# A change to a kernel

A Trainium2 kernel in raw Bass for eight cores. Each change is traced through the code before it is run; then its result is given, and at the end why.

## The inputs

From the reference program:

~~~python
D_MODEL = 1024
BATCH = 8
SEQ = 4096
DEPTH = 1
D_RNN = 1024
RNN_BLOCKS = 16
RNN_BLOCK_W = D_RNN // RNN_BLOCKS
CONV_W = 4
LRU_C = 8.0
N_Q_HEADS = 16
N_KV_HEADS = 4
GROUP = N_Q_HEADS // N_KV_HEADS
HEAD_DIM = 64
D_ATTN = N_Q_HEADS * HEAD_DIM
D_KV = N_KV_HEADS * HEAD_DIM
WINDOW = 128
BLOCK = 128
ALIBI_MAX_BIAS = 8.0
N_BRANCH = 2
EPS = 1e-6
SPLIT_SIZES = (D_RNN, D_RNN, D_ATTN, D_KV, D_KV, D_ATTN, N_BRANCH * D_MODEL)
D_IN = sum(SPLIT_SIZES)
SPLIT_POINTS = tuple(int(v) for v in np.cumsum(SPLIT_SIZES)[:-1])
def setup_inputs(seed: int = 0) -> dict:
    key = jax.random.key(seed)
    ks = jax.random.split(key, 16)
    f32 = jnp.float32
    x = jax.random.normal(ks[0], (BATCH, SEQ, D_MODEL), f32)
    pre_norm_g = 1.0 + 0.05 * jax.random.normal(ks[1], (DEPTH, D_MODEL), f32)
    w_in = jax.random.normal(ks[2], (DEPTH, D_MODEL, D_IN), f32) * D_MODEL ** -0.5
    b_gate = 0.01 * jax.random.normal(ks[3], (DEPTH, N_BRANCH * D_MODEL), f32)
    conv_w = jax.random.normal(ks[4], (DEPTH, CONV_W, D_RNN), f32) * CONV_W ** -0.5
    conv_b = 0.01 * jax.random.normal(ks[5], (DEPTH, D_RNN), f32)
    w_rg_a = jax.random.normal(ks[6], (DEPTH, RNN_BLOCKS, RNN_BLOCK_W, RNN_BLOCK_W), f32) * RNN_BLOCK_W ** -0.5
    b_rg_a = 0.01 * jax.random.normal(ks[7], (DEPTH, RNN_BLOCKS, RNN_BLOCK_W), f32)
    w_rg_x = jax.random.normal(ks[8], (DEPTH, RNN_BLOCKS, RNN_BLOCK_W, RNN_BLOCK_W), f32) * RNN_BLOCK_W ** -0.5
    b_rg_x = 0.01 * jax.random.normal(ks[9], (DEPTH, RNN_BLOCKS, RNN_BLOCK_W), f32)
    a0 = jax.random.uniform(ks[10], (DEPTH, D_RNN), f32, minval=0.9, maxval=0.999)
    a_base = a0 ** (1.0 / LRU_C)
    lru_lambda = jnp.log(a_base) - jnp.log1p(-a_base)
    attn_sinks = 0.5 * jax.random.normal(ks[11], (DEPTH, N_Q_HEADS), f32)
    w_rnn_out = jax.random.normal(ks[12], (DEPTH, D_RNN, D_MODEL), f32) * D_RNN ** -0.5
    w_attn_out = jax.random.normal(ks[13], (DEPTH, D_ATTN, D_MODEL), f32) * D_ATTN ** -0.5
    w_out = jax.random.normal(ks[14], (DEPTH, D_MODEL, D_MODEL), f32) * D_MODEL ** -0.5
    post_norm_g = 1.0 + 0.05 * jax.random.normal(ks[15], (DEPTH, D_MODEL), f32)
    return {"x": x, "pre_norm_g": pre_norm_g, "w_in": w_in, "b_gate": b_gate,
            "conv_w": conv_w, "conv_b": conv_b, "w_rg_a": w_rg_a, "b_rg_a": b_rg_a,
            "w_rg_x": w_rg_x, "b_rg_x": b_rg_x, "lru_lambda": lru_lambda,
            "attn_sinks": attn_sinks, "w_rnn_out": w_rnn_out, "w_attn_out": w_attn_out,
            "w_out": w_out, "post_norm_g": post_norm_g}
~~~

## The kernel

This version passes the check below. Parts that the changes do not touch are left out, as marked.

~~~python
import numpy as np
from contextlib import ExitStack
import concourse.bass as bass
import concourse.mybir as mybir
from concourse.bass_utils import run_bass_kernel_spmd
F32 = mybir.dt.float32
BF16 = mybir.dt.bfloat16
AF = mybir.ActivationFunctionType
ALU = mybir.AluOpType
D = 1024
T = 4096
TC = 512
NCH = T // TC
EPS = 1e-6
N_CORES = 8
NP = 38
NRING = 6
NEG = -1.0e30
PV_CW = 0
PV_CB = 32
PV_BA = 40
PV_BX = 48
PV_LAM = 56
PV_BG = 64
PV_QS = 80
PV_SINK = 88
PV_N = 104
SLOPES = [2.0 ** (-8.0 * (i + 1) / 16.0) for i in range(16)]
DC_HBA, DC_HBX, DC_HBG, DC_S, DC_HS, DC_NSINK = 0, 8, 16, 32, 40, 48
P_K, P_Q, P_V, P_RX, P_AG, P_RG, P_ML, P_MO, P_O = 0, 1, 5, 6, 10, 14, 18, 26, 34
SEMS = """setup_v setup_a identf ident tiles bank0 bank1 bank2 bank3 bank4 bank5
 ld_pv ld_gpre ld_gpost ld_dmask ld_wga ld_wgx
 ws0 ws1 ws2 ws3 ws4 ws5 xt0 xt1 xres0 xres1 st0 st1
 ssf rs1 rstf h
 xrh cst cv0 cva cvb_ cv cvb a e2 w hm u y hst tg ygr
 agt s_full stt ex rc snk yg kprev vprev
 mrg osq ssr ssr1 ssr2 ob""".split() + ["cast%d" % i for i in range(21)]
CASTS = [(0, 1), (1, 2), (2, 3), (5, 6), (6, 7), (10, 11), (11, 12), (14, 15), (7, 8), (3, 5), (15, 16), (8, 10), (16, 18), (12, 14), (18, 20),
         (26, 28), (20, 23), (28, 31), (23, 26), (31, 34), (34, 38)]
def cast_of(piece):
    for i, (p0, p1) in enumerate(CASTS):
        if p0 <= piece < p1:
            return i
def head(p, h, i):
    return 8 * p + 4 * (i // 2) + 2 * h + i % 2
def steps(nch):
    for tt in range(4):
        yield "Fs", 0, tt
    for tt in range(4):
        yield "Ft", 0, tt
    for n in range(nch + 1):
        cur, old, nxt = n < nch, n > 0, n + 1 < nch
        def merge(m):
            if old:
                yield "ML", n - 1, m
                yield "MO", n - 1, m
        def out(*ks):
            if old:
                for k in ks:
                    yield "O", n - 1, k
        def ahead(ph, *tts):
            if nxt:
                for tt in tts:
                    yield ph, n + 1, tt
        def rx(i):
            yield "RX", n, 2 * i
            yield "RX", n, 2 * i + 1
            yield "CV", n, 2 * i
            yield "CV", n, 2 * i + 1
        def gates(i):
            yield "CB", n, 2 * i
            yield "GA", n, 2 * i
            yield "CB", n, 2 * i + 1
            yield "GA", n, 2 * i + 1
        def rec(i):
            yield "RG", n, 2 * i
            yield "RS", n, i
            yield "RG", n, 2 * i + 1
            yield "RY", n, 2 * i
            yield "RY", n, 2 * i + 1
        if not cur:
            yield "T", n - 1, 14
            yield "T", n - 1, 15
            yield "ML", n - 1, 0
            yield "PV", n - 1, 7
            yield "ML", n - 1, 1
            yield "YT", n - 1, 7
            yield "MO", n - 1, 0
            yield "MO", n - 1, 1
            for m in range(2, 8):
                yield from merge(m)
            yield from out(*range(8))
            continue
        proj = {
            0: [("Q", n, 2), ("Q", n, 3)],
            1: [("V", n, 0), ("V", n, 1), *rx(0)],
            2: [("AG", n, 0), ("AG", n, 1), ("AG", n, 2), ("AG", n, 3), *gates(0)],
            3: [*merge(0), *rec(0)],
            4: [*merge(1), *rx(1)],
            5: [("Q", n, 4), ("Q", n, 5), *merge(2)],
            6: [*gates(1), ("Q", n, 6), ("Q", n, 7), *rec(1)],
            7: [*merge(3), *rx(2)],
            8: [*merge(4), *gates(2)],
            9: [*merge(5), *rec(2)],
            10: [("AG", n, 4), ("AG", n, 5), ("AG", n, 6), ("AG", n, 7)],
            11: [*rx(3), *merge(6)],
            12: [*gates(3), *merge(7), *ahead("Fs", 0, 1)],
            13: [*rec(3), *out(0, 1)],
            14: [*out(2), *ahead("Ft", 0, 1), *ahead("Fs", 2, 3), *out(3, 4)],
            15: [*out(5, 6), *ahead("Ft", 2, 3), *out(7)],
        }
        yield "K", n, 0
        yield "Q", n, 0
        yield "Q", n, 1
        yield "K", n, 1
        for k in range(16):
            u = k // 2
            prev = (n, u - 1) if u else (n - 1, 7)
            yield "S", n, k
            if prev[0] >= 0:
                if k % 2 == 0:
                    yield "T", prev[0], 2 * prev[1]
                    yield "T", prev[0], 2 * prev[1] + 1
                else:
                    yield "PV", prev[0], prev[1]
                    if u == 0:
                        yield "VP", n - 1, 0
            yield from proj[k]
            if prev[0] >= 0 and k % 2:
                yield "YT", prev[0], prev[1]
            if k == 7:
                yield "KP", n, 0
        yield "KP", n, 1
def ring_tiles(ph, ch, i):
    if ph == "GA":
        return [("ga", ch, i), ("gx", ch, i)]
    if ph == "ML":
        return [("ml", ch, 2 * i), ("ml", ch, 2 * i + 1)]
    if ph == "MO":
        return [("mo", ch, 2 * i), ("mo", ch, 2 * i + 1)]
    if ph in ("RX", "RG", "K", "Q", "V", "AG", "T", "PV", "YT", "O", "Ft"):
        return [(ph, ch, i)]
    return []
def pieces_of(ph, i):
    if ph == "RX":
        return [P_RX + i // 2]
    if ph == "RG":
        return [P_RG + i // 2]
    if ph == "K":
        return [P_K]
    if ph == "V":
        return [P_V]
    if ph == "Q":
        return [P_Q + i // 2]
    if ph == "AG":
        return [P_AG + i // 4 * 2, P_AG + i // 4 * 2 + 1]
    if ph == "ML":
        return [P_ML + i]
    if ph == "MO":
        return [P_MO + i]
    if ph == "O":
        return [P_O + i % 2 * 2, P_O + i % 2 * 2 + 1]
    return []
def build_program(nch=NCH):
    nc = bass.Bass("TRN2", target_bir_lowering=False)
    def inp(name, shape):
        return nc.dram_tensor(name, shape, F32, kind="ExternalInput").ap()
    x = inp("x", [T, D])
    wP = inp("wP", [NP, 128, 8, 256])
    wG = inp("wG", [2, 128, 8, 128])
    pvec = inp("pvec", [128, PV_N])
    gbc = inp("gbc", [2, 128, 1024])
    dmask_d = inp("dmask", [128, 2, 256])
    out = nc.dram_tensor("out", [T, D], F32, kind="ExternalOutput").ap()
    scr = nc.dram_tensor("scr", [NP, 128, 8, 256], BF16, kind="Internal").ap()
# ... lines 176 to 187 left out
    hb = [sb("hb%d" % i, [128, 1024], BF16) for i in range(2)]
    xres = [sb("xres%d" % i, [128, 1024], F32) for i in range(2)]
    ot = [sb("ot%d" % i, [128, 1024], F32) for i in range(2)]
    junk = sb("junk", [128, 512], BF16)
    hT = [sb("hT%d" % i, [128, 8, TC], BF16) for i in range(2)]
# ... lines 193 to 198 left out
    SC = [sb("SC%d" % i, [128, 4, 257], F32) for i in range(2)]
# ... lines 200 to 208 left out
    TG = [sb("TG%d" % i, [128, TC], F32) for i in range(2)]
# ... lines 210 to 215 left out
    rstf = sb("rstf", [128, 4], F32)
    sso = sb("sso", [128, 8], F32)
    nhalf = sb("nhalf", [128, 1], F32)
    nm = [sb("nm%d" % i, [128, 4], F32) for i in range(2)]
    den = [sb("den%d" % i, [128, 8], F32) for i in range(2)]
    rden = [sb("rden%d" % i, [128, 8], F32) for i in range(2)]
    BK = [nc.alloc_psum_tensor("bk%d" % i, [128, 512], F32) for i in range(6)]
    SB = [nc.alloc_psum_tensor("sbk%d" % i, [128, 512], F32) for i in range(2)]
    def P(H):
        return probs[H % 3]
    def PT(U):
        return PTb[U % 2]
    def M(n, k):
        return Mt[n % 2 * 2 + k][:]
    def A(n):
        return At[n % 2][:]
    def W(n):
        return Wt[n % 2][:]
    order = list(steps(nch))
    ring = {}
    for ph, ch, i in order:
        for key in ring_tiles(ph, ch, i):
            t = len(ring)
            ring[key] = (t, t % 6, t // 6)
    uses, use_of, last_tile = [], {}, []
    for ph, ch, i in order:
        for p in pieces_of(ph, i):
            if (ch, p) not in use_of:
                use_of[ch, p] = len(uses)
                uses.append(p)
                last_tile.append(0)
            last_tile[use_of[ch, p]] = ring[ring_tiles(ph, ch, i)[-1]][0]
    def bank(key):
        return BK[ring[key][1]]
    with ExitStack() as es:
        S = {name: es.enter_context(nc.semaphore("s_" + name)) for name in SEMS}
        block = es.enter_context(nc.Block())
        def freed(key):
            return S["bank%d" % ring[key][1]]
        def wait_room(e, key):
            t, b, k = ring[key]
            if k:
                e.wait_ge(S["bank%d" % b], k)
        def wait_tile(e, key):
            e.wait_ge(S["tiles"], ring[key][0] + 1)
        def wait_read(e, key):
            t, b, k = ring[key]
            e.wait_ge(S["bank%d" % b], k + 1)
        @block.sync
        def _(e):
            e.dma_start(out=pv[:], in_=pvec).then_inc(S["ld_pv"], 16)
            issued = 0
            def load_x(ch, tt):
                N = ch * 4 + tt
                if N >= 2:
                    e.wait_ge(S["h"], N - 1)
                e.dma_start(out=xt[N % 2][:], in_=x[N * 128:(N + 1) * 128, :]).then_inc(S["xt%d" % (N % 2)], 16)
            def load_res(ch, tt):
                N = ch * 4 + tt
                if N >= 2:
                    e.wait_ge(S["st%d" % (N % 2)], 16 * (N // 2))
                e.dma_start(out=xres[N % 2][:], in_=x[N * 128:(N + 1) * 128, :]).then_inc(S["xres%d" % (N % 2)], 16)
            for ph, ch, i in order:
                for p in pieces_of(ph, i):
                    while issued < min(use_of[ch, p] + NRING, len(uses)):
                        e.wait_ge(S["cast%d" % cast_of(uses[issued])], 16)
                        if issued >= NRING:
                            e.wait_ge(S["tiles"], last_tile[issued - NRING] + 1)
                        s = issued % NRING
                        e.dma_start(out=wring[s][:], in_=scr[uses[issued]]).then_inc(S["ws%d" % s], 16)
                        issued += 1
                if ph == "Fs" and ch == 0:
                    load_x(0, i)
                    if i == 0:
                        e.dma_start(out=gpre[:], in_=gbc[0]).then_inc(S["ld_gpre"], 16)
                    if i == 3:
                        e.dma_start(out=dmask[:], in_=dmask_d).then_inc(S["ld_dmask"], 16)
                        e.dma_start(out=gpost[:], in_=gbc[1]).then_inc(S["ld_gpost"], 16)
                elif ph == "S" and i == 9 and ch + 1 < nch:
                    load_x(ch + 1, 0)
                    load_x(ch + 1, 1)
                elif ph == "Fs" and ch and i < 2:
                    load_x(ch, i + 2)
                elif ph == "MO" and i == 4:
                    load_res(ch, 0)
                    load_res(ch, 1)
                elif ph == "O" and i % 2:
                    N = ch * 4 + i // 2
                    e.wait_ge(S["ob"], N + 1)
                    e.dma_start(out=out[N * 128:(N + 1) * 128, :], in_=xres[N % 2][:]).then_inc(S["st%d" % (N % 2)], 16)
                    if i // 2 < 2:
                        load_res(ch, i // 2 + 2)
            for s in range(2):
                e.wait_ge(S["st%d" % s], 16 * nch * 2)
        @block.tensor
        def _(e):
            def weights(ph, ch, i, j=0):
                k = use_of[ch, pieces_of(ph, i)[j]]
                e.wait_ge(S["ws%d" % (k % NRING)], 16 * (k // NRING + 1))
                return wring[k % NRING]
            def project(key, ws, j, rhs):
                wait_room(e, key)
                for d in range(8):
                    ins = e.matmul(bank(key)[:], lhsT=ws[:, d, j * 128:(j + 1) * 128], rhs=rhs[:, d, :], start=(d == 0), stop=(d == 7))
                ins.then_inc(S["tiles"], 1)
            def AG(ch, i):
                t0 = i % 4 * 128
                wait_room(e, ("AG", ch, i))
                for k in range(2):
                    ws = weights("AG", ch, i, k)
                    for d in range(8):
                        ins = e.matmul(bank(("AG", ch, i))[:, k * 256:(k + 1) * 256], lhsT=hT[ch % 2][:, d, t0:t0 + 128],
                                       rhs=ws[:, d, :], start=(d == 0), stop=(d == 7))
                ins.then_inc(S["tiles"], 1)
            def RX(ch, i):
                project(("RX", ch, i), weights("RX", ch, i), i % 2, hT[ch % 2])
            def RG(ch, i):
                project(("RG", ch, i), weights("RG", ch, i), i % 2, hT[ch % 2])
            def K(ch, i):
                if i == 0:
                    for tt in range(4):
                        wait_read(e, ("Ft", ch, tt))
                project(("K", ch, i), weights("K", ch, i), i, hT[ch % 2])
            def Q(ch, i):
                project(("Q", ch, i), weights("Q", ch, i), i % 2, hT[ch % 2])
            def V(ch, i):
                ws = weights("V", ch, i)
                wait_room(e, ("V", ch, i))
                for k in range(2):
                    t0 = (2 * i + k) * 128
                    for d in range(8):
                        ins = e.matmul(bank(("V", ch, i))[:, k * 256:(k + 1) * 256], lhsT=hT[ch % 2][:, d, t0:t0 + 128],
                                       rhs=ws[:, d, :], start=(d == 0), stop=(d == 7))
                ins.then_inc(S["tiles"], 1)
            def GA(ch, c):
                n = ch * 8 + c
                if n == 0:
                    e.wait_ge(S["ld_wga"], 16)
                    e.wait_ge(S["ld_wgx"], 16)
                e.wait_ge(S["cvb"], n + 1)
                wait_room(e, ("ga", ch, c))
                e.matmul(bank(("ga", ch, c))[:], lhsT=wga[:, c, :], rhs=cvb[n % 2][:], start=True, stop=True).then_inc(S["tiles"], 1)
                wait_room(e, ("gx", ch, c))
                e.matmul(bank(("gx", ch, c))[:], lhsT=wgx[:, c, :], rhs=cvb[n % 2][:], start=True, stop=True).then_inc(S["tiles"], 1)
            def Sc(ch, k):
                u, h = k // 2, k % 2
                p, b = u // 4, u % 4
                H = ch * 16 + k
                wait_read(e, ("Q", ch, 4 * p + 2 * h))
                wait_read(e, ("Q", ch, 4 * p + 2 * h + 1))
                wait_read(e, ("K", ch, p))
                for r in range(2):
                    if H:
                        e.wait_ge(S["stt"], 4 * (H - 1) + 2 * r + 2)
                    pr = slice(r * 64, (r + 1) * 64)
                    for jj in range(2):
                        ins = e.matmul(SB[r][:, jj * 256:(jj + 1) * 256], lhsT=qT[pr, 4 * p + 2 * h + jj, b * 128:(b + 1) * 128],
                                       rhs=kbuf[p][pr, b * 128:b * 128 + 256], start=True, stop=True)
                    ins.then_inc(S["s_full"], 1)
            def Tr(ch, k):
                H = ch * 16 + k
                e.wait_ge(S["ex"], 4 * (H + 1))
                wait_room(e, ("T", ch, k))
                bb = bank(("T", ch, k))[:].bitcast(BF16)
                for i in range(4):
                    for kb in range(2):
                        c0 = ((i // 2 * 2 + kb) * 2 + i % 2) * 128
                        ins = e.transpose(bb[:, c0:c0 + 128], P(H)[:, i, kb * 128:(kb + 1) * 128], ident[:])
                ins.then_inc(S["tiles"], 1)
# ... lines 385 to 400 left out
            def YT(ch, u):
                U = ch * 8 + u
                e.wait_ge(S["yg"], U + 1)
                wait_room(e, ("YT", ch, u))
                bb = bank(("YT", ch, u))[:].bitcast(BF16)
                for c in range(4):
                    ins = e.transpose(bb[:, c * 128:(c + 1) * 128], yg[U % 2][:, c * 128:(c + 1) * 128], ident[:])
                ins.then_inc(S["tiles"], 1)
            def ML(ch, m):
                ws = weights("ML", ch, m)
                project(("ml", ch, 2 * m), ws, 0, hT[ch % 2])
                project(("ml", ch, 2 * m + 1), ws, 1, hT[ch % 2])
            def MO(ch, m):
                ws = weights("MO", ch, m)
                if m == 0:
                    e.wait_ge(S["ygr"], ch * 8 + 8)
                project(("mo", ch, 2 * m), ws, 0, ygr[ch % 2])
                if m == 0:
                    for u in range(8):
                        wait_read(e, ("YT", ch, u))
                project(("mo", ch, 2 * m + 1), ws, 1, yga[ch % 2])
            def O(ch, k):
                tt, hf = k // 2, k % 2
                if k == 0:
                    e.wait_ge(S["mrg"], ch * 8 + 8)
                wait_room(e, ("O", ch, k))
                for j in range(2):
                    ws = weights("O", ch, k, j)
                    for m in range(8):
                        ins = e.matmul(bank(("O", ch, k))[:, j * 256:(j + 1) * 256], lhsT=mrg[:, m, tt * 128:(tt + 1) * 128],
                                       rhs=ws[:, m, :], start=(m == 0), stop=(m == 7))
                ins.then_inc(S["tiles"], 1)
            def Ft(ch, tt):
                N = ch * 4 + tt
                e.wait_ge(S["h"], N + 1)
                if N == 0:
                    e.wait_ge(S["ident"], 1)
                wait_room(e, ("Ft", ch, tt))
                bb = bank(("Ft", ch, tt))[:].bitcast(BF16)
                for d in range(8):
                    ins = e.transpose(bb[:, d * 128:(d + 1) * 128], hb[N % 2][:, d * 128:(d + 1) * 128], ident[:])
                ins.then_inc(S["tiles"], 1)
            e.wait_ge(S["setup_v"], 1)
            for ph, ch, i in order:
                if ph == "RX":
                    RX(ch, i)
                elif ph == "RG":
                    RG(ch, i)
                elif ph == "GA":
                    GA(ch, i)
# ... lines 451 to 454 left out
                elif ph == "V":
                    V(ch, i)
                elif ph == "AG":
                    AG(ch, i)
                elif ph == "S":
                    Sc(ch, i)
# ... lines 461 to 464 left out
                elif ph == "YT":
                    YT(ch, i)
                elif ph == "ML":
                    ML(ch, i)
                elif ph == "MO":
                    MO(ch, i)
                elif ph == "O":
                    O(ch, i)
                elif ph == "Ft":
                    Ft(ch, i)
        @block.scalar
        def _(e):
# ... lines 477 to 480 left out
            for ph, ch, i in order:
                if ph == "Fs":
                    N = ch * 4 + i
                    e.wait_ge(S["xt%d" % (N % 2)], 16 * (N // 2 + 1))
                    if N >= 2:
                        wait_tile(e, ("Ft", (N - 2) // 4, (N - 2) % 4))
                    if N >= 4:
                        e.wait_ge(S["rs1"], N - 3)
                    e.activation(out=hb[N % 2][:], in_=xt[N % 2][:], func=AF.Square, accum_out=ssf[:, N % 4:N % 4 + 1]).then_inc(S["ssf"], 1)
                elif ph == "Ft":
                    wait_tile(e, ("Ft", ch, i))
                    if ch >= 2 and i == 0:
                        wait_tile(e, ("ml", ch - 2, 15))
                    e.activation(out=hT[ch % 2][:, :, i * 128:(i + 1) * 128],
                                 in_=bank(("Ft", ch, i))[:].bitcast(BF16).rearrange("p (d t) -> p d t", d=8),
                                 func=AF.Identity).then_inc(freed(("Ft", ch, i)), 1)
                elif ph == "RX":
                    n = ch * 8 + i
# ... lines 499 to 502 left out
                    e.activation(out=xr[n % 2][:, 3:3 + TC], in_=bank(("RX", ch, i))[:], func=AF.Identity).then_inc(freed(("RX", ch, i)), 1)
                elif ph == "CB":
                    n = ch * 8 + i
                    e.wait_ge(S["cv"], n + 1)
# ... lines 507 to 525 left out
                elif ph == "RS":
                    n = ch * 8 + 2 * i
                    e.wait_ge(S["e2"], n + 2)
                    e.activation(out=e2[:], in_=e2[:], func=AF.Sqrt, scale=-0.25, bias=0.25).then_inc(S["hm"], 1)
                elif ph == "RG":
                    n = ch * 8 + i
                    wait_tile(e, ("RG", ch, i))
                    if n >= 2:
                        e.wait_ge(S["ygr"], n - 1)
                    e.activation(out=TG[n % 2][:], in_=bank(("RG", ch, i))[:], func=AF.Tanh, scale=0.5).then_inc(S["tg"], 1)
                elif ph == "K":
                    wait_tile(e, ("K", ch, i))
# ... lines 538 to 541 left out
                    wait_tile(e, ("Q", ch, i))
# ... lines 543 to 546 left out
                elif ph == "V":
                    wait_tile(e, ("V", ch, i))
                    if ch:
                        e.wait_ge(S["vprev"], ch)
                    e.activation(out=vbuf[:, 1 + 2 * i:3 + 2 * i, :], in_=bank(("V", ch, i))[:].rearrange("p (t d) -> p t d", t=2),
                                 func=AF.Identity).then_inc(freed(("V", ch, i)), 1)
                elif ph == "AG":
                    wait_tile(e, ("AG", ch, i))
                    if ch or i >= 4:
                        e.wait_ge(S["yg"], ch * 8 + i - 3)
                    e.activation(out=sg[i % 4][:], in_=bank(("AG", ch, i))[:], func=AF.Tanh, scale=0.5).then_inc(S["agt"], 1)
                elif ph == "S":
                    H = ch * 16 + i
# ... lines 560 to 563 left out
                    U = ch * 8 + u
# ... lines 565 to 569 left out
                    for k in range(4):
                        c = 4 * (k // 2) + 2 * h + k % 2
                        e.wait_ge(S["stt"], 4 * H + k + 1)
                        e.activation(out=P(H)[:, k, 0:257], in_=SC[s][:, k, :], func=AF.Exp, scale=-1.0, bias=nm[s][:, k:k + 1],
                                     accum_out=den[U % 2][:, c:c + 1]).then_inc(S["ex"], 1)
                elif ph == "T" and i % 2 == 0:
                    U, h = ch * 8 + i // 2, i % 2
                    wait_tile(e, ("T", ch, i))
# ... lines 578 to 582 left out
                elif ph == "YT":
                    p, b = i // 4, i % 4
                    wait_tile(e, ("YT", ch, i))
                    if ch >= 2 and i == 0:
                        wait_tile(e, ("mo", ch - 2, 15))
                    e.activation(out=yga[ch % 2][:, 4 * p:4 * p + 4, b * 128:(b + 1) * 128],
                                 in_=bank(("YT", ch, i))[:].bitcast(BF16)[:, 0:512].rearrange("p (j q) -> p j q", j=4),
                                 func=AF.Identity).then_inc(freed(("YT", ch, i)), 1)
                elif ph == "ML":
                    n = ch * 8 + i
                    if n >= 2:
# ... lines 594 to 598 left out
                elif ph == "O":
                    N, hf = ch * 4 + i // 2, i % 2
                    k = 2 * N + hf
                    wait_tile(e, ("O", ch, i))
                    if k:
# ... lines 604 to 606 left out
                    e.activation(out=junk[:], in_=bank(("O", ch, i))[:], func=AF.Square,
                                 accum_out=sso[:, N % 2 * 2 + hf:N % 2 * 2 + hf + 1]).then_inc(S["osq"], 1)
        @block.vector
        def _(e):
# ... lines 611 to 619 left out
            e.wait_ge(S["ld_pv"], 16)
            e.tensor_scalar(out=dc[:, DC_HBA:DC_HBA + 16], in0=pv[:, PV_BA:PV_BA + 16], scalar1=0.5, scalar2=None, op0=ALU.mult)
            e.tensor_scalar(out=dc[:, DC_HBG:DC_HBG + 16], in0=pv[:, PV_BG:PV_BG + 16], scalar1=0.5, scalar2=None, op0=ALU.mult)
            e.tensor_scalar(out=dc[:, DC_NSINK:DC_NSINK + 16], in0=pv[:, PV_SINK:PV_SINK + 16], scalar1=-1.0, scalar2=None, op0=ALU.mult)
            e.wait_ge(S["setup_a"], 2)
            e.tensor_scalar(out=dc[:, DC_HS:DC_HS + 8], in0=dc[:, DC_S:DC_S + 8], scalar1=-4.0, scalar2=None,
                            op0=ALU.mult).then_inc(S["setup_v"], 1)
            for ph, ch, i in order:
                if ph == "Fs":
                    N = ch * 4 + i
# ... lines 630 to 632 left out
                    e.scalar_tensor_tensor(out=hb[N % 2][:], in0=xt[N % 2][:], scalar=rstf[:, N % 4:N % 4 + 1], in1=gpre[:],
                                           op0=ALU.mult, op1=ALU.mult).then_inc(S["h"], 1)
                elif ph == "CV":
                    n = ch * 8 + i
# ... lines 637 to 639 left out
                    for k in (2, 1, 0):
                        ins = e.scalar_tensor_tensor(out=cacc[n % 2][:], in0=xr[n % 2][:, k:k + TC],
                                                     scalar=pv[:, PV_CW + i * 4 + k:PV_CW + i * 4 + k + 1],
                                                     in1=cacc[n % 2][:], op0=ALU.mult, op1=ALU.add)
                        if k == 2:
                            ins.then_inc(S["cva"], 1)
# ... lines 646 to 651 left out
                elif ph == "GA":
                    n = ch * 8 + i
                    e.wait_ge(S["cv"], n + 1)
                    wait_read(e, ("gx", ch, i))
                    e.scalar_tensor_tensor(out=W(n), in0=W(n), scalar=1.0, in1=cacc[n % 2][:], op0=ALU.add,
                                           op1=ALU.mult).then_inc(S["w"], 1)
                elif ph == "RG":
                    n = ch * 8 + i
                    e.wait_ge(S["tg"], n + 1)
                    e.scalar_tensor_tensor(out=TG[n % 2][:], in0=TG[n % 2][:], scalar=1.0, in1=bank(("RG", ch, i))[:], op0=ALU.add,
                                           op1=ALU.mult).then_inc(freed(("RG", ch, i)), 1)
                elif ph == "RY":
                    n = ch * 8 + i
# ... lines 665 to 667 left out
                    e.tensor_tensor_scan(out=W(n), data0=A(n), data1=W(n), initial=hstate[:, i:i + 1],
                                         op0=ALU.mult, op1=ALU.add).then_inc(S["y"], 1)
                    e.wait_ge(S["y"], n + 1)
                    e.tensor_copy(out=hstate[:, i:i + 1], in_=W(n)[:, TC - 1:TC]).then_inc(S["hst"], 1)
                    wait_read(e, ("RG", ch, i))
                    if ch >= 2:
                        wait_tile(e, ("mo", ch - 2, 14))
                    e.scalar_tensor_tensor(out=ygr[ch % 2][:, i, :], in0=TG[n % 2][:], scalar=0.5, in1=W(n), op0=ALU.mult,
                                           op1=ALU.mult).then_inc(S["ygr"], 1)
                elif ph == "AG":
                    k = ch * 8 + i
                    e.wait_ge(S["agt"], k + 1)
                    e.scalar_tensor_tensor(out=sg[i % 4][:], in0=sg[i % 4][:], scalar=1.0, in1=bank(("AG", ch, i))[:], op0=ALU.add,
                                           op1=ALU.mult).then_inc(freed(("AG", ch, i)), 1)
                elif ph == "S":
                    H = ch * 16 + i
                    u, h, s = i // 2, i % 2, H % 2
                    p = u // 4
                    if H == 0:
                        e.wait_ge(S["ld_dmask"], 16)
                    if H >= 2:
                        e.wait_ge(S["ex"], 4 * (H - 1))
                    if u % 4 == 0:
                        c0 = DC_NSINK + 8 * p + 4 * h
                        if H == 0:
                            e.wait_ge(S["setup_v"], 2)
                        e.tensor_copy(out=SC[s][:, :, 256:257], in_=dc[:, c0:c0 + 4].rearrange("p (a b) -> p a b", b=1)).then_inc(S["snk"], 1)
                    msk = dmask[:, 1, :] if ch == 0 and u % 4 == 0 else dmask[:, 0, :]
                    for k in range(4):
                        hd = 8 * p + 4 * h + k
                        e.wait_ge(S["s_full"], 2 * H + k // 2 + 1)
                        e.tensor_tensor_reduce(out=SC[s][:, k, 0:256], in0=SB[k // 2][:, k % 2 * 256:(k % 2 + 1) * 256], in1=msk,
                                               scale=-SLOPES[head(p, h, k)], scalar=dc[:, DC_NSINK + hd:DC_NSINK + hd + 1],
                                               op0=ALU.add, op1=ALU.min, accum_out=nm[s][:, k:k + 1]).then_inc(S["stt"], 1)
                elif ph == "T" and i % 2:
                    U, h = ch * 8 + i // 2, i % 2
                    wait_tile(e, ("T", ch, i))
                    if U >= 2:
                        wait_tile(e, ("PV", (U - 2) // 8, (U - 2) % 8))
                    e.tensor_copy(out=PT(U)[:, :, h * 256:(h + 1) * 256],
                                  in_=bank(("T", ch, i))[:].bitcast(BF16).rearrange("p (a b) -> p a b", a=4)
                                  ).then_inc(freed(("T", ch, i)), 1)
                elif ph == "PV":
                    p, b, U = i // 4, i % 4, ch * 8 + i
                    e.wait_ge(S["ex"], 8 * (U + 1))
                    if U >= 2:
                        wait_read(e, ("PV", (U - 2) // 8, (U - 2) % 8))
                    e.reciprocal(out=rden[U % 2][:], in_=den[U % 2][:]).then_inc(S["rc"], 1)
                    e.wait_ge(S["rc"], U + 1)
                    wait_tile(e, ("PV", ch, i))
                    if U:
                        e.wait_ge(S["yg"], U)
                    e.tensor_tensor(out=yo[:].rearrange("p (a b) -> p a b", a=8), in0=bank(("PV", ch, i))[:].rearrange("p (a b) -> p a b", a=8),
                                    in1=rden[U % 2][:].rearrange("p (a b) -> p a b", b=1).broadcast_to([128, 8, 64]),
                                    op=ALU.mult).then_inc(freed(("PV", ch, i)), 1)
                    wait_read(e, ("PV", ch, i))
                    wait_read(e, ("AG", ch, i))
                    if U >= 2:
                        wait_tile(e, ("YT", (U - 2) // 8, (U - 2) % 8))
                    e.scalar_tensor_tensor(out=yg[U % 2][:], in0=yo[:], scalar=0.5, in1=sg[i % 4][:], op0=ALU.mult,
                                           op1=ALU.mult).then_inc(S["yg"], 1)
                elif ph == "MO":
                    n = ch * 8 + i
                    for k in range(2):
                        wait_tile(e, ("mo", ch, 2 * i + k))
                        wait_read(e, ("ml", ch, 2 * i + k))
                        e.scalar_tensor_tensor(out=M(n, k), in0=M(n, k), scalar=1.0, in1=bank(("mo", ch, 2 * i + k))[:], op0=ALU.add,
                                               op1=ALU.mult).then_inc(freed(("mo", ch, 2 * i + k)), 1)
                elif ph == "O":
                    N, hf = ch * 4 + i // 2, i % 2
                    if N == 0 and hf == 0:
                        e.wait_ge(S["ld_gpost"], 16)
                    if N >= 2:
                        e.wait_ge(S["ob"], N - 1)
                    e.wait_ge(S["osq"], 2 * N + hf + 1)
                    e.tensor_tensor(out=ot[N % 2][:, hf * 512:(hf + 1) * 512], in0=bank(("O", ch, i))[:],
                                    in1=gpost[:, hf * 512:(hf + 1) * 512], op=ALU.mult).then_inc(freed(("O", ch, i)), 1)
                    if hf == 1:
                        e.wait_ge(S["ssr2"], N + 1)
                        e.wait_ge(S["xres%d" % (N % 2)], 16 * (N // 2 + 1))
                        wait_read(e, ("O", ch, i - 1))
                        wait_read(e, ("O", ch, i))
                        e.scalar_tensor_tensor(out=xres[N % 2][:], in0=ot[N % 2][:], scalar=sso[:, 4 + N % 4:5 + N % 4], in1=xres[N % 2][:],
                                               op0=ALU.mult, op1=ALU.add).then_inc(S["ob"], 1)
        @block.gpsimd
        def _(e):
            e.wait_ge(S["identf"], 1)
            e.affine_select(out=identf[:], in_=identf[:], pattern=[[-1, 128]], compare_op=ALU.not_equal, fill=1.0, base=0,
                            channel_multiplier=1).then_inc(S["identf"], 1)
            for k, (p0, p1) in enumerate(CASTS):
                e.dma_start(out=scr[p0:p1], in_=wP[p0:p1]).then_inc(S["cast%d" % k], 16)
                if k == 0:
                    e.dma_start(out=wga[:], in_=wG[0]).then_inc(S["ld_wga"], 16)
                    e.dma_start(out=wgx[:], in_=wG[1]).then_inc(S["ld_wgx"], 16)
            e.wait_ge(S["setup_v"], 1)
            e.wait_ge(S["ld_pv"], 16)
            for ph, ch, i in order:
                if ph == "Fs":
                    N = ch * 4 + i
                    r = rstf[:, N % 4:N % 4 + 1]
                    e.wait_ge(S["ssf"], N + 1)
                    if N >= 4:
                        e.wait_ge(S["h"], N - 3)
                    e.tensor_scalar(out=r, in0=ssf[:, N % 4:N % 4 + 1], scalar1=1.0 / D, scalar2=EPS, op0=ALU.mult,
                                    op1=ALU.add).then_inc(S["rs1"], 1)
                    e.wait_ge(S["rs1"], N + 1)
                    e.tensor_tensor(out=r, in0=r, in1=nhalf[:], op=ALU.pow).then_inc(S["rstf"], 1)
                elif ph == "RX":
                    n = ch * 8 + i
                    if n >= 2:
                        e.wait_ge(S["cv"], n - 1)
                    if ch:
                        e.wait_ge(S["cst"], n - 7)
                    e.tensor_copy(out=xr[n % 2][:, 0:3], in_=cstate[:, i, 0:3]).then_inc(S["xrh"], 1)
                    wait_read(e, ("RX", ch, i))
                    e.wait_ge(S["xrh"], n + 1)
                    e.tensor_copy(out=cstate[:, i, 0:3], in_=xr[n % 2][:, TC:TC + 3]).then_inc(S["cst"], 1)
                elif ph == "CV":
                    n = ch * 8 + i
                    if n >= 2:
                        e.wait_ge(S["w"], n - 1)
                        e.wait_ge(S["cvb"], n - 1)
                    e.tensor_scalar(out=cacc[n % 2][:], in0=xr[n % 2][:, 3:3 + TC], scalar1=pv[:, PV_CW + i * 4 + 3:PV_CW + i * 4 + 4],
                                    scalar2=pv[:, PV_CB + i:PV_CB + i + 1], op0=ALU.mult, op1=ALU.add).then_inc(S["cv0"], 1)
                elif ph == "GA":
                    n = ch * 8 + i
                    e.wait_ge(S["a"], n + 1)
                    if n >= 2:
                        e.wait_ge(S["u"], n - 1)
                    e.tensor_tensor(out=e2[:, n % 2, :], in0=A(n), in1=A(n), op=ALU.mult).then_inc(S["e2"], 1)
                elif ph == "RY":
                    n = ch * 8 + i
                    e.wait_ge(S["hm"], ch * 4 + i // 2 + 1)
                    e.wait_ge(S["w"], n + 1)
                    e.tensor_tensor(out=W(n), in0=W(n), in1=e2[:, n % 2, :], op=ALU.mult).then_inc(S["u"], 1)
                elif ph == "KP":
                    e.wait_ge(S["s_full"], 32 * ch + 16 * (i + 1))
                    wait_read(e, ("K", ch, i))
                    e.tensor_copy(out=kbuf[i][:, 0:128], in_=kbuf[i][:, TC:TC + 128]).then_inc(S["kprev"], 1)
                elif ph == "VP":
                    wait_tile(e, ("PV", ch, 7))
                    wait_read(e, ("V", ch, 1))
                    e.tensor_copy(out=vbuf[:, 0, :], in_=vbuf[:, 4, :]).then_inc(S["vprev"], 1)
                elif ph == "MO":
                    n = ch * 8 + i
                    wait_read(e, ("mo", ch, 2 * i))
                    wait_read(e, ("mo", ch, 2 * i + 1))
                    if ch and i == 0:
                        wait_tile(e, ("O", ch - 1, 7))
                    e.tensor_tensor(out=mrg[:, i, :], in0=M(n, 0), in1=M(n, 1), op=ALU.add).then_inc(S["mrg"], 1)
                elif ph == "O" and i % 2:
                    N = ch * 4 + i // 2
                    s = sso[:, 4 + N % 4:5 + N % 4]
                    k = N % 2 * 2
                    e.wait_ge(S["osq"], 2 * N + 2)
                    if N >= 4:
                        e.wait_ge(S["ob"], N - 3)
                    e.tensor_tensor(out=s, in0=sso[:, k:k + 1], in1=sso[:, k + 1:k + 2], op=ALU.add).then_inc(S["ssr"], 1)
                    e.wait_ge(S["ssr"], N + 1)
                    e.tensor_scalar(out=s, in0=s, scalar1=1.0 / D, scalar2=4.0 * EPS, op0=ALU.mult, op1=ALU.add).then_inc(S["ssr1"], 1)
                    e.wait_ge(S["ssr1"], N + 1)
                    e.tensor_tensor(out=s, in0=s, in1=nhalf[:], op=ALU.pow).then_inc(S["ssr2"], 1)
    mybir.codegen_inst_isa_subclasses(nc)
    return nc
def _layouts(pre_norm_g, w_in, b_gate, conv_w, conv_b, w_rg_a, b_rg_a, w_rg_x, b_rg_x,
             lru_lambda, attn_sinks, w_rnn_out, w_attn_out, w_out, post_norm_g):
    f = np.float32
    W = np.ascontiguousarray(w_in[0], dtype=f)
    Wd = W.reshape(8, 128, 6656)
    o_rx, o_rg, o_q, o_k, o_v, o_ag, o_ml = 0, 1024, 2048, 3072, 3328, 3584, 4608
    def cols(c0, n):
        return Wd[:, :, c0:c0 + n].transpose(1, 0, 2)
    def headcols(o, t):
        p, j = t // 4, t % 4
        return [cols(o + (8 * p + j) * 64, 64), cols(o + (8 * p + 4 + j) * 64, 64)]
    wr = w_rnn_out[0].reshape(8, 128, 1024).transpose(1, 0, 2)
    wa = w_attn_out[0].reshape(8, 128, 1024).transpose(1, 0, 2)
    def cat(parts):
        return np.concatenate(parts, axis=2)
# ... lines 847 to 885 left out
_NC_CACHE = {}
# ... lines 887 to 901 left out
~~~

## The check

Each version is built for the chip and then run in the instruction-level simulator with its race detector on. The run must end, and the outputs must be finite and agree with the reference within bounds. A version can fail by a data race, a semaphore race, a deadlock, NaN or inf, wrong values, a read of memory that it has not written, or a refusal by the build. The simulator fills memory that was never written with NaN and refuses most reads of bytes that still belong to an earlier tile.

## Change 1, to the kernel above

~~~diff
--- before.py
+++ after.py
@@ -58,6 +58,9 @@
             if old:
                 for k in ks:
                     yield "O", n - 1, k
+        def add(tt, ch=n - 1):
+            if ch >= 0:
+                yield "OB", ch, tt
         def ahead(ph, *tts):
             if nxt:
                 for tt in tts:
@@ -65,17 +68,20 @@
         def rx(i):
             yield "RX", n, 2 * i
             yield "RX", n, 2 * i + 1
+        def conv(i):
             yield "CV", n, 2 * i
             yield "CV", n, 2 * i + 1
+        def cast(i):
+            yield "CB", n, 2 * i
+            yield "CB", n, 2 * i + 1
         def gates(i):
-            yield "CB", n, 2 * i
             yield "GA", n, 2 * i
-            yield "CB", n, 2 * i + 1
             yield "GA", n, 2 * i + 1
+        def rg(i):
+            yield "RG", n, 2 * i
+            yield "RG", n, 2 * i + 1
         def rec(i):
-            yield "RG", n, 2 * i
             yield "RS", n, i
-            yield "RG", n, 2 * i + 1
             yield "RY", n, 2 * i
             yield "RY", n, 2 * i + 1
         if not cur:
@@ -89,25 +95,29 @@
             yield "MO", n - 1, 1
             for m in range(2, 8):
                 yield from merge(m)
-            yield from out(*range(8))
+            for tt in range(4):
+                yield from out(2 * tt, 2 * tt + 1)
+                if tt:
+                    yield from add(tt - 1)
+            yield from add(3)
             continue
         proj = {
-            0: [("Q", n, 2), ("Q", n, 3)],
-            1: [("V", n, 0), ("V", n, 1), *rx(0)],
-            2: [("AG", n, 0), ("AG", n, 1), ("AG", n, 2), ("AG", n, 3), *gates(0)],
-            3: [*merge(0), *rec(0)],
-            4: [*merge(1), *rx(1)],
-            5: [("Q", n, 4), ("Q", n, 5), *merge(2)],
-            6: [*gates(1), ("Q", n, 6), ("Q", n, 7), *rec(1)],
-            7: [*merge(3), *rx(2)],
-            8: [*merge(4), *gates(2)],
-            9: [*merge(5), *rec(2)],
-            10: [("AG", n, 4), ("AG", n, 5), ("AG", n, 6), ("AG", n, 7)],
-            11: [*rx(3), *merge(6)],
+            0: [("Q", n, 2), ("Q", n, 3), *rx(0), *add(2, n - 2)],
+            1: [("V", n, 0), ("V", n, 1), *conv(0), *add(3, n - 2)],
+            2: [("AG", n, 0), ("AG", n, 1), ("AG", n, 2), ("AG", n, 3), *cast(0)],
+            3: [*gates(0), *merge(0), *rg(0)],
+            4: [*rec(0), *merge(1), *rx(1)],
+            5: [*conv(1), ("Q", n, 4), ("Q", n, 5), *merge(2), *cast(1)],
+            6: [*gates(1), ("Q", n, 6), ("Q", n, 7), *rg(1)],
+            7: [*rec(1), *merge(3), *rx(2)],
+            8: [*conv(2), *merge(4), *cast(2)],
+            9: [*gates(2), *merge(5), *rg(2)],
+            10: [*rec(2), *rx(3), ("AG", n, 4), ("AG", n, 5), ("AG", n, 6), ("AG", n, 7)],
+            11: [*conv(3), *merge(6), *cast(3)],
             12: [*gates(3), *merge(7), *ahead("Fs", 0, 1)],
-            13: [*rec(3), *out(0, 1)],
-            14: [*out(2), *ahead("Ft", 0, 1), *ahead("Fs", 2, 3), *out(3, 4)],
-            15: [*out(5, 6), *ahead("Ft", 2, 3), *out(7)],
+            13: [*rg(3), *rec(3), *out(0, 1)],
+            14: [*out(2), *ahead("Ft", 0, 1), *ahead("Fs", 2, 3), *out(3, 4), *add(0)],
+            15: [*out(5, 6), *ahead("Ft", 2, 3), *out(7), *add(1)],
         }
         yield "K", n, 0
         yield "Q", n, 0
@@ -296,15 +306,15 @@
                     load_x(ch + 1, 1)
                 elif ph == "Fs" and ch and i < 2:
                     load_x(ch, i + 2)
-                elif ph == "MO" and i == 4:
+                elif ph == "ML" and i == 6:
                     load_res(ch, 0)
                     load_res(ch, 1)
-                elif ph == "O" and i % 2:
-                    N = ch * 4 + i // 2
+                elif ph == "OB":
+                    N = ch * 4 + i
                     e.wait_ge(S["ob"], N + 1)
                     e.dma_start(out=out[N * 128:(N + 1) * 128, :], in_=xres[N % 2][:]).then_inc(S["st%d" % (N % 2)], 16)
-                    if i // 2 < 2:
-                        load_res(ch, i // 2 + 2)
+                    if i in (1, 2):
+                        load_res(ch, i + 1)
             for s in range(2):
                 e.wait_ge(S["st%d" % s], 16 * nch * 2)
         @block.tensor
@@ -742,13 +752,14 @@
                     e.wait_ge(S["osq"], 2 * N + hf + 1)
                     e.tensor_tensor(out=ot[N % 2][:, hf * 512:(hf + 1) * 512], in0=bank(("O", ch, i))[:],
                                     in1=gpost[:, hf * 512:(hf + 1) * 512], op=ALU.mult).then_inc(freed(("O", ch, i)), 1)
-                    if hf == 1:
-                        e.wait_ge(S["ssr2"], N + 1)
-                        e.wait_ge(S["xres%d" % (N % 2)], 16 * (N // 2 + 1))
-                        wait_read(e, ("O", ch, i - 1))
-                        wait_read(e, ("O", ch, i))
-                        e.scalar_tensor_tensor(out=xres[N % 2][:], in0=ot[N % 2][:], scalar=sso[:, 4 + N % 4:5 + N % 4], in1=xres[N % 2][:],
-                                               op0=ALU.mult, op1=ALU.add).then_inc(S["ob"], 1)
+                elif ph == "OB":
+                    N = ch * 4 + i
+                    e.wait_ge(S["ssr2"], N + 1)
+                    e.wait_ge(S["xres%d" % (N % 2)], 16 * (N // 2 + 1))
+                    wait_read(e, ("O", ch, 2 * i))
+                    wait_read(e, ("O", ch, 2 * i + 1))
+                    e.scalar_tensor_tensor(out=xres[N % 2][:], in0=ot[N % 2][:], scalar=sso[:, 4 + N % 4:5 + N % 4], in1=xres[N % 2][:],
+                                           op0=ALU.mult, op1=ALU.add).then_inc(S["ob"], 1)
         @block.gpsimd
         def _(e):
             e.wait_ge(S["identf"], 1)
~~~

### Trace

1. Hunks in diff order.
 - `steps`: new generator `add(tt, ch=n - 1)` yields a new phase `OB`.
 - `steps`: `rx`, `gates`, `rec` are split into `rx`, `conv`, `cast`, `gates`, `rg`, `rec`. This touches xr, cacc, cvb, W, e2, TG and the order of ring tiles.
 - `steps`, tail branch (`not cur`): `out` in pairs with `add` behind.
 - `steps`, `proj`: pieces move between steps 0 to 15. `add(2, n - 2)` and `add(3, n - 2)` go to steps 0 and 1, `add(0)` and `add(1)` to steps 14 and 15.
 - sync: the first residual loads move from `MO` 4 to `ML` 6; the store moves to `OB`; loads 2 and 3 follow `OB` 1 and 2. This touches xres, st0/st1, xres0/xres1.
 - vector: the final residual add moves from the `O` branch to an `OB` branch. This touches ot, xres, sso, ob, ssr2.

2. `OB` key and tables. `ring_tiles` and `pieces_of` return [] for `OB`, so no tile or weight slot is taken. `ch >= 0` guards n=0 and n=1: at n=1, `add(2, n - 2)` has ch=-1 and yields nothing. Default `ch=n - 1` is bound when `def` runs in the loop body, so it is this n. Nothing wrong there.

3. Split of the recurrent path: does any self-wait now precede its producer? Chunk 0:
 - Step 0 has RX 0,1; step 1 CV 0,1; step 2 CB 0,1; step 3 GA 0,1 and RG 0,1; step 4 RS 0, RY 0,1, then RX 2,3.
 - gpsimd `RX` n=2 waits `cv` >= 1 and n=3 waits `cv` >= 2; both CVs come at step 1.
 - `CV` n=2 at step 5 waits `w` >= 1 and `cvb` >= 1, from GA 0 at step 3 and CB 0 at step 2.
 - `CV` n=3 wants 2 of each, also supplied.
 - gpsimd `GA` n=2 at step 6 waits `u` >= 1 from RY 0 at step 4.

 The order holds, and each of these waits still names the same pair slot n % 2.

4. TG and the ring. RG 0 and RG 1 both precede RY 0. They use TG[0] and TG[1], so neither overwrites the other. RG 2 at step 6 has scalar wait `ygr` >= 1, and RY 0 at step 4 gives it. Vector `RG` frees the bank in its own branch, before RY reads TG, and RY does `wait_read(("RG", ch, i))`. The last trip is similar: rg(3) and rec(3) both sit at step 13, with gates(3) at step 12. Parts of the scalar `GA` and `CB` branches are left out, so their waits on A and cvb cannot be checked here.

5. Weight order. `uses` is rebuilt from `order`, and the tensor engine walks the same `order`, so moving RX ahead of V only permutes the ring. All casts are issued by gpsimd before its loop, without waits between them. No blocked prefetch arises.

6. Residual loads on sync, middle trip, chunk 2 loading at `ML` 6 (step 11 of n=3). load_res(2, 0) has N=8 and waits st0 >= 64. Slot 0 stores so far are tt 0 and 2 of chunks 0 and 1, with chunk 1's tt 2 stored at step 0 of n=3: four stores, 64. load_res(2, 2) follows OB 1 with N=10, waiting st0 >= 80: a fifth store at OB 0. load_res(2, 3) follows OB 2 and waits st1 >= 80 from OB 1. Counts agree in the steady state.

7. Vector waits in the moved block. The `OB` branch keeps `ssr2`, `xres` and both `wait_read` lines, so its own inputs are ordered. What stays in `O` is

 `if N >= 2: e.wait_ge(S["ob"], N - 1)`

 It protects ot[N % 2] from being overwritten before the residual add of N-2 reads it. Question: does the add of N-2 still come before the first half of N on the vector queue? Before the change the add for N-2 ran at hf == 1 of its own O, always earlier.

8. Run by hand at n=1, chunk 0. Step 13 yields O 0, 1. Step 14 yields O 2, Ft 0, 1, Fs 2, 3, O 3, O 4, then `add(0)`. Step 15 yields O 5, 6, Ft 2, 3, O 7, `add(1)`.
 - O 0 and 1: N=0, no ob wait.
 - O 2 and 3: N=1, no ob wait.
 - O 4: N=2, so `e.wait_ge(S["ob"], 1)`.

 The only increment of `ob` is the `scalar_tensor_tensor` in the vector engine's own `OB` branch. OB 0 comes after O 4 in `order`, so `ob` is 0 at this wait. The vector queue is strict FIFO by the Trainium skill's TensorE page, and the wait sits in the same instruction stream ahead of the increment. Nothing else raises `ob`. The vector engine stops there for ever.

9. Could a smaller schedule accident let it through? No: the increment is not on another engine, and the count is 0 on every schedule. The same conflict would come again at later chunks: O 4 of chunk c needs ob >= 4c+1, while only 4c adds precede it. Step 15 is no better: O 6 has N=3, needs ob >= 2, and only add(0) would be behind it.

10. Effect on the others. PE passes O 4 and later tiles until a bank that the vector should free is wanted; gpsimd and scalar stall on vector products such as `h`; sync waits at OB 0 for `ob` >= 1. All end in waits, with no further progress.

11. Tail branch, briefly. For n = nch it yields out(0,1), out(2,3), add(0), out(4,5), add(1), out(6,7), add(2), add(3), all for chunk nch-1. There O 4 follows add(0) and O 6 follows add(1), so the local order is good. However `add(2, n - 2)` and `add(3, n - 2)` exist only in `proj`, which the tail skips by `continue`. Chunk 6 never gets OB 2 and 3. load_res(7, 0) has N=28 and waits st0 >= 224 against 13 stores, 208. That is a second hang, later than the first.

12. Any data race before step 14 of n=1? xres is untouched until `ML` 6 of chunk 0, with N=0, 1 unguarded and first use. ot is written at O 0 to 3 into both slots once. The moved recurrent pieces closed in steps 3 and 4, apart from the unseen lines.

13. Weighing: the ob wait at O 4 of chunk 0 is certain on every schedule and met first; the lost adds of chunk 6 come second and have the same class. The forecast is a deadlock, with the vector engine waiting on its own later add.

Verdict before the run: it deadlocks (chance of passing: 2 in 100).

### Result

The version deadlocked.

~~~text
DeadlockException: Deadlock detected!
simulate(): machine quiescent with 5 timeline(s) still parked — deadlock:
  Core 0: DVE waits for an instruction of its own.
  Core 0: DVE is stuck at I-18254 (EventSemaphore, just before kernel.py:753): s_ob (Sem163) is 0 and must be >= 1. DVE I-18261 (TensorScalarPtr, kernel.py:761) would add 1, but comes 7 instructions after this wait, on the same engine; 29 more instructions would add to it.
  Core 0: SP is stuck at I-249 (EventSemaphore, just before kernel.py:295): s_tiles (Sem104) is 214 and must be >= 215. PE I-3668 (Matmult, kernel.py:440) would add 1, but comes 18 instructions after I-3650, where PE is stuck; 809 more instructions would add to it.
  Core 0: ACT is stuck at I-14098 (EventSemaphore, just before kernel.py:583): s_stt (Sem151) is 124 and must be >= 125. DVE I-23417 (ISA, kernel.py:709) would add 1, but comes 11 instructions after I-18254, where DVE is stuck; 387 more instructions would add to it.
  Core 0: PE is stuck at I-3650 (EventSemaphore, just before kernel.py:440): s_bank4 (Sem109) is 34 and must be >= 35. ACT I-14149 (Activation, kernel.py:590) would add 1, but comes 51 instructions after I-14098, where ACT is stuck; 135 more instructions would add to it.
  Core 0: PL is stuck at I-22017 (EventSemaphore, just before kernel.py:836): s_osq (Sem159) is 5 and must be >= 6. ACT I-14109 (Activation, kernel.py:617) would add 1, but comes 11 instructions after I-14098, where ACT is stuck; 58 more instructions would add to it.
~~~

## Trying a fix

Steps 8 and 9 found it, step 11 the second loss. DVE I-18254 is the wait of O 4 for `s_ob` >= 1; I-18261, seven instructions later, is OB 0. PE's `s_bank4` >= 35 wants O 4's bank for O 7, whose tile SP awaits as `s_tiles` >= 215.

~~~diff
--- before.py
+++ after.py
@@ -86,4 +86,6 @@
             yield "RY", n, 2 * i + 1
         if not cur:
+            yield from add(2, n - 2)
+            yield from add(3, n - 2)
             yield "T", n - 1, 14
             yield "T", n - 1, 15
@@ -117,6 +119,6 @@
             12: [*gates(3), *merge(7), *ahead("Fs", 0, 1)],
             13: [*rg(3), *rec(3), *out(0, 1)],
-            14: [*out(2), *ahead("Ft", 0, 1), *ahead("Fs", 2, 3), *out(3, 4), *add(0)],
-            15: [*out(5, 6), *ahead("Ft", 2, 3), *out(7), *add(1)],
+            14: [*out(2), *ahead("Ft", 0, 1), *ahead("Fs", 2, 3), *out(3), *add(0), *out(4)],
+            15: [*out(5), *add(1), *out(6), *ahead("Ft", 2, 3), *out(7)],
         }
         yield "K", n, 0
~~~

OB 0 now precedes O 4 and OB 1 precedes O 6, so each `ob` wait follows its increment. The tail supplies chunk 6's adds 2 and 3 before the last residual loads. At O 1 sync still waits for O 7's tile, but OB 0 and OB 1 use loads issued at `ML` 6, so no cycle forms. The remaining risk is a hazard of the recurrent split in left-out lines. Chance of passing: 86 in 100.

The patched version passed the check.

The run confirms that the two hunks together pass; it does not prove the tail hunk alone, and the patched version was not run on a chip. The patch cures the fault: the `ob` wait stays. It gives up part of the delay of OB 0 and OB 1, which no longer trail O 4 and O 7; OB 2 and OB 3 stay deferred. The tail adds could stand anywhere before `ML` 6, in order.

## Why change 1 failed

A wait in an in-order stream cannot be met by an increment that stands later in the same stream. The Trainium skill's TensorE page gives VectorE as strict FIFO. In the earlier passing kernel the add sat in the `O` branch under `hf == 1`, so the add for N-2 always preceded the wait. A chip would hang too, since the wait stands ahead of its only increment in one stream.

The trace in hindsight. The forecast was right. Steps 7 and 8 decided it.

Step 10 is false twice. "sync waits at OB 0 for `ob` >= 1": SP stops earlier, at the prefetch wait reached at O 1. "gpsimd and scalar stall on vector products such as `h`": ACT does stall on a vector product, `stt`, so that half holds, but PL stalls on `osq`, which ACT raises.

Step 11's second fault is real by the code; its hang was not run. The message's one adder plus 29 more make 30 for 32 blocks, so chunk 6 loses two. The patched version adds them at the head of the tail branch.

Steps 3 and 4 hold for the printed lines. Step 4 left the unprinted scalar branches open; the deadlock does not settle them, but the patched version keeps the same recurrent order and passed.

To carry over. When an instruction moves later in an engine's own order, find each wait on its semaphore that stays in that engine's stream and compare its count with the increments now issued ahead of it, for the first trip that takes the wait and for the tail loop.
